# A change to a kernel

A Trainium2 kernel in raw Bass. Each change is traced through the code before it is run; then its result is given, and at the end why.

## The inputs

From the reference program:

~~~python
D_MODEL = 1024
BATCH = 1
SEQ = 512
DEPTH = 2
GRID_W = 64
CTX_LEN = 256
N_MIXERS = 2
N_FNET_LAYERS = (DEPTH + 1) // 2
N_RWKV_LAYERS = DEPTH // 2
N_VRES_LAYERS = N_RWKV_LAYERS - 1
FNET_GROUPS = 4
FNET_GROUP_DIM = D_MODEL // FNET_GROUPS
HEAD_SIZE = 64
N_HEADS = D_MODEL // HEAD_SIZE
D_DECAY_LORA = 64
D_AAA_LORA = 64
D_MV_LORA = 32
D_GATE_LORA = 128
N_DIRS = 2
N_EXPERTS = 16
D_EXPERT = 1024
CAPACITY_FACTOR = 2
NORM_EPS = 1e-6
LNX_EPS = 64e-5
HEAD_DIM = 64
N_GROUP_HEADS = 4
GROUP_WIDTH = N_GROUP_HEADS * HEAD_DIM
MIX_WIDTH = 4 * GROUP_WIDTH
MLA_Q_RANK = 256
MLA_KV_RANK = 128
MLA_NOPE = 64
MLA_ROPE = 32
MLA_V = 64
SWA_KV_HEADS = 2
SWA_WINDOW = 128
IDX_HEADS = 8
IDX_DIM = 32
DSA_TOPK = 256
FOX_HEADS = 4
D_FF = 4 * D_MODEL
ROPE_THETA = 10000.0
Q_BLOCK = 128
EPS = 1e-6
IN_WIDTH = sum(IN_SPLITS)
_drawn_inputs = setup_inputs
def setup_inputs(seed=0):
    out = dict(first_inputs(seed))
    for name, value in second_inputs(seed + 1).items():
        if name != "x":
            out[name + "_2"] = value
    return out
def setup_inputs(seed=0):
    import zlib
    import numpy as np
    out = dict(_drawn_inputs(seed))
    spreads = {}
    factors = {'ada_b': 3.033,
     'fnet_bo': 7.535,
     'rw_w1': 3.38,
     'rw_w2': 3.361,
     'rw_lnx_b': 8.0,
     'mla_q_norm_2': 8.0,
     'mla_kv_norm_2': 5.794,
     'swa_sinks_2': 8.0,
     'fox_b_f_2': 3.88}
    for name, (base, spread) in spreads.items():
        noise = np.random.default_rng([zlib.crc32(name.encode()), seed]).standard_normal(out[name].shape)
        drawn = base * np.exp(spread * noise) if base else spread * noise
        out[name] = __import__('jax').numpy.asarray(drawn.astype(out[name].dtype))
    for name, factor in factors.items():
        out[name] = (out[name] * factor).astype(out[name].dtype)
    return out
~~~

## The kernel

This version passes the check below. Parts that the changes do not touch are left out, as marked.

~~~python
import concourse.bass as bass
from concourse import mybir
from contextlib import ExitStack, contextmanager
import itertools
import math
import numpy as np
D = 1024
KT = D // 128
NX, NC = 512, 256
NE = 16
CAPX, CAPC = 2 * NX // NE, 2 * NC // NE
FILL = CAPX + CAPC
HALF = 512
RING = 3
ADA_SLABS, FNET_SLABS, EXPERT_SLABS, RWKV_SLABS, LAYER_SLABS = 12, 3, 6, 9, 24
# ... lines 16 to 20 left out
HEADS = 4
# ... lines 22 to 26 left out
_n = 0
# ... lines 28 to 33 left out
_n = 0
# ... lines 35 to 42 left out
_n = 0
# ... lines 44 to 48 left out
FN = {}
_n = 0
for _name, _w in [("C", 2 * 129), ("S", 2 * 128), ("cx", 2 * 257), ("cc", 129), ("sx", 2 * 255), ("sc", 127), ("alt", 386), ("w128", 1024)]:
    FN[_name] = (_n, _n + _w)
# ... lines 53 to 163 left out
AT_BANK, AT_FREE = {}, {}
# ... lines 165 to 180 left out
        self.order, self.last = order, 0
    def next(self, *name):
        at = place_in(self.order, name)
        n, self.last = at - self.last, at
        assert n > 0, name
        return n
    def one(self, *name):
        n = self.next(*name)
        assert n == 1, name
        return n
    def rest(self):
        n, self.last = len(self.order) - self.last, 0
# ... lines 193 to 197 left out
    def at(self, more=0):
# ... lines 199 to 211 left out
}
XS_BANK = {"xs0": 2, "xs1": 3, "xsc0": 0, "xsc1": 1}
# ... lines 214 to 222 stand in the diff
    True: {
        "g0x": (4, "dve", "ys0", 1), "g0c": (5, "dve", "ys0", 1), "u0x": (2, "dve", "sc1", 1), "u0c": (3, "dve", "sc1", 1),
# ... lines 225 to 244 left out
class Side:
# ... lines 246 to 250 left out
        self.first = False
    def add(self, name):
        self.t[name].n += 1
        return 1
# ... lines 255 to 270 left out
    def slot(self):
        name = self.source()
        return self.t[name].n % RING + (RING if name == "more" else 0)
    def landed(self):
        turn = self.t[self.source()]
        v = 16 * (turn.n // RING + 1)
        for i, per in turn.loops:
            v = i * (16 * per // RING) + v
        return v
    def next_slab(self):
        at = self.slot()
        self.t[self.source()].n += 1
        return (self.K.first_ring if self.first else self.K.ring)[at]
    @contextmanager
    def loop(self, name, turns):
        first = {k: t.n for k, t in self.t.items()}
# ... lines 287 to 297 left out
def build(nc, slabs_d, vecs_d, tabs1_d, tabs2_d, aux_d, lora_d, x_d, ctx_d, out_d, kv_d):
# ... lines 299 to 303 left out
    with stack:
        def sb(name, shape):
            return stack.enter_context(nc.sbuf_tensor(name, shape, f32))
        def sem(name):
            return stack.enter_context(nc.semaphore(name))
        ring = [sb(f"ring{s}", [128, KT, HALF]) for s in range(RING)]
        resx, resc = sb("resx", [128, KT, NX]), sb("resc", [128, KT, NC])
        hx, hc = sb("hx", [128, KT, NX]), sb("hc", [128, KT, NC])
        vecs, tabs1 = sb("vecs_sb", [128, NVEC]), sb("tabs1_sb", [128, NTAB1])
        mod = sb("mod", [128, 2, 6, KT, 2])
# ... lines 314 to 316 left out
        work = sb("work", [128, WORK])
        PB = stack.enter_context(nc.psum_tensor("bank", [128, 8, 512], f32))
        P = [PB[:, i, :] for i in range(8)]
        slab_loaded = [sem(f"slab_loaded{s}") for s in range(2 * RING)]
# ... lines 321 to 324 left out
        norm_dve, norm_act, norm_pe, norm_pool = (sem(n) for n in ("norm_dve", "norm_act", "norm_pe", "norm_pool"))
# ... lines 326 to 333 left out
        ad_pe, ad_dve, ad_act, x_loaded, context_loaded, waves_loaded = (sem(n) for n in ("ad_pe", "ad_dve", "ad_act", "x_loaded", "context_loaded", "waves_loaded"))
        rt_pe, rt_dve, rt_act, places_loaded = (sem(n) for n in ("rt_pe", "rt_dve", "rt_act", "places_loaded"))
        xs_filled, xs_drained, xs_drained_act = (sem(n) for n in ("xs_filled", "xs_drained", "xs_drained_act"))
        slab_used, filled, drained, fed, mix_used = (sem(n) for n in ("slab_used", "filled", "drained", "fed", "mix_used"))
        asked, answered, tables_loaded, aux_loaded, stored = (sem(n) for n in ("asked", "answered", "tables_loaded", "aux_loaded", "stored"))
# ... lines 339 to 341 left out
        def vec(name):
            return vecs[:, VEC[name][0]:VEC[name][1]]
# ... lines 344 to 353 left out
        def flat(t):
            return t[:, :, :].rearrange("p a b -> p (a b)")
        ident, ones, headones = tab("ident"), tab("ones"), tab("headones")
# ... lines 357 to 361 left out
        rwp = vec("rwp").rearrange("p (q j) -> p q j", q=KT + 1)
        router = vec("router").rearrange("p (l k e) -> p l k e", l=2, k=KT)
        layer2 = vec("layer2").rearrange("p (l j) -> p l j", l=2)
        segx = (resx, hx, NX, 0)
        segc = (resc, hc, NC, 1)
        sqx, sqc = cut(work, 0, KT, NX), cut(work, KT * NX, KT, NC)
        rstd = cut(work, KT * (NX + NC), NX + NC)
# ... lines 369 to 376 stand in the diff
        AO, o = cut(work, o, 3, 4 * 128), o + 12 * 128
# ... lines 378 to 381 left out
        w128, o = cut(work, o, D), o + D
        assert o <= 16384
        ux, uc = cut(work, 16384, KT, NX), cut(work, 16384 + KT * NX, KT, NC)
        wsum = [cut(work, 16384 + 4096 * q, 8, HALF) for q in range(2)]
        o = 16384 + 8192
        nyq, o = cut(work, o, KT, 2), o + 2 * KT
        ghalf, o = cut(work, o, KT, 2), o + 2 * KT
        ngate, o = cut(work, o, KT, 2), o + 2 * KT
# ... lines 390 to 399 left out
        slot, o = cut(work, o, 768), o + 768
# ... lines 401 to 412 left out
        index = stack.enter_context(nc.sbuf_tensor("index", [128, 2], mybir.dt.uint32))
# ... lines 414 to 418 left out
        token_places = flat(pickx)
        best, best_place = slot[0:48, 0:CAPX], slot[0:48, CAPX:2 * CAPX]
        places_x, gates_x, places_c, gates_c = (slot[:, 2 * CAPX + NE // 2 * q:2 * CAPX + NE // 2 * (q + 1)] for q in range(4))
        before = KT * (NX + NC) + NX + NC
        wide_router, before = cut(work, before, 2, KT, 32), before + 2 * KT * 32
# ... lines 424 to 430 stand in the diff
        sum_rows = htok[:, 2:6, :]
        assert o - 2 * D <= WORK - RING * KT * HALF
        xsTc = cut(left, 0, KT, 2 * CAPC)
        gactc, hidc = cut(expert_rows, 0, 2, HALF // 2), expert_rows[:, HALF:HALF + HALF // 2]
        hidTc, o = cut(work, o, KT, 2 * CAPC), o + KT * 2 * CAPC
        putc, o = cut(work, o, NC), o + NC
        ysc, o = cut(work, o, 2, HALF // 2), o + HALF
# ... lines 438 to 442 left out
        K.ring = ring + [cut(work, WORK - (RING - q) * KT * HALF, KT, HALF) for q in range(RING)]
# ... lines 444 to 529 left out
        S, o = cut(work, o, HEADS, NX), o + HEADS * NX
# ... lines 531 to 535 left out
        of, rows_b = o2, {}
# ... lines 537 to 567 left out
        spread, o = cut(tabs1, o, 256), o + 256
# ... lines 569 to 604 left out
        def ex_count(order, l, i, name, first=0):
# ... lines 606 to 616 left out
        def rt_done(engine, name):
            order, count = {"pe": (RT_PE, rt_pe), "dve": (RT_DVE, rt_dve), "act": (RT_ACT, rt_act)}[engine]
            return count, place_in(order, (name,))
# ... lines 620 to 650 left out
        def level_banks(kind, g):
            b = {"H": (0, 4), "HT": (2, 6), "last": (2, 0)}[kind][g]
# ... lines 653 to 656 left out
        FIRST_PRE = (P[6], P[7]), (P[4], P[5])
        lv_dve, lv_act, lv_pool = (sem(n) for n in ("lv_dve", "lv_act", "lv_pool"))
# ... lines 659 to 669 stand in the diff
                at = n % (2 * RING)
                sp.dma_start(K.ring[at].rearrange("p a b -> p (a b)") if at >= RING else flat(ring[at]), slabs_d[first]).then_inc(slab_loaded[at], 16)
            def load_first(n, first):
                at = (n - ADA_SLABS - FNET_SLABS) % (2 * RING)
                sp.dma_start(K.first_ring[at].rearrange("p a b -> p (a b)") if at > RING else flat(K.first_ring[at]), slabs_d[first]).then_inc(slab_loaded[at], 16)
            def single(first, last, apart):
                for n in range(first, last):
                    sp.wait_ge(slab_used, n + 1 - apart)
                    load(n + RING)
            def experts(l, first, apart):
                others = {1: ("act", "g0"), 3: ("dve", "hid0"), 5: ("act", "g1"), 7: ("dve", "hid1"), 10: ("dve", "ys0"), 11: ("dve", "ys1")}
                def pair(i, last=False):
                    by_pe = 0
                    for q in range(12):
# ... lines 684 to 689 left out
                        else:
                            by_pe += 1
                            sp.wait_ge(slab_used, i * 6 + (first - apart + by_pe))
# ... lines 693 to 697 left out
                pair(NE // 2 - 1, True)
            for n in range(RING):
                load(n)
            e0 = ADA_SLABS + FNET_SLABS + LATE_SLABS
            m0 = e0 + NE * EXPERT_SLABS
            r0 = m0 + LATEST_SLABS
            e1 = r0 + RWKV_SLABS
# ... lines 705 to 724 stand in the diff
            sp.wait_ge(*rt_done("dve", "rows"))
            sp.dma_start(token_places, tabs1_d[:, TAB1["places"][0]:TAB1["places"][1]]).then_inc(places_loaded, 16)
            for n in range(f0, e0):
                sp.wait_ge(slab_used, n + 1)
                if n == f0 + RING:
                    sp.wait_ge(gathered, 32)
                load_first(n + 2 * RING, n + 2 * RING)
# ... lines 732 to 760 left out
            sp.wait_ge(slab_used, r0 + 7 - 48)
# ... lines 762 to 771 left out
        def _(pe):
# ... lines 773 to 793 left out
            def kept_warm(b, n, width=512):
                for _ in range(n):
                    pe.matmul(b[:, 0:width], ident, tabs1[:, 0:width], start=True, stop=True)
# ... lines 797 to 807 left out
            def dense(segs, first=None, again=None):
                pe.wait_ge(slab_loaded[me.slot()], me.landed())
# ... lines 810 to 820 left out
                pe.drain().then_inc(slab_used, 1)
# ... lines 822 to 827 left out
            ad = Steps(AD_PE)
            pe.wait_ge(tables_loaded, 32)
            def ada_slab(n):
                pe.wait_ge(slab_loaded[me.slot()], me.landed())
                w = me.next_slab()
                q = n % 4
                for k in range(KT):
                    for g in range(4):
                        m = mm(P[7][32 * g:32 * g + 32, 128 * q:128 * q + 128], cs[:, k, :], w[:, k, 128 * g:128 * g + 128], k, KT)
                if q == 3:
                    m.then_inc(ad_pe, ad.one("summed", n // 4))
                pe.drain().then_inc(slab_used, 1)
            def ada_turned(g):
                pe.wait_ge(*ad_done("act", "copied", g))
# ... lines 842 to 848 stand in the diff
                w = me.next_slab()
                bank, q = (P[4], n) if n < 4 else (P[5], n - 4) if n < 6 else (P[2], n - 6) if n < 10 else (P[4], n - 10)
# ... lines 851 to 855 left out
                pe.drain().then_inc(slab_used, 1)
# ... lines 857 to 867 left out
            m.then_inc(ad_pe, ad.one("sums"))
# ... lines 869 to 871 left out
            pe.wait_ge(fed, me.next("fed"))
# ... lines 873 to 885 stand in the diff
                        pe.wait_ge(drained, me.reused())
                    b = me.next_bank()
                    name, wide_ = ("S", 128) if part is AO else ("C", 129)
                    for q in range(2):
                        for k in range(2):
                            kt = 4 * pair + 2 * q + k
                            if i == 0:
                                shifted(kt)
                            if i == 4:
# ... lines 895 to 911 stand in the diff
                mm(b[0:n, 0:257], of(AN)[0:2, :], fn("alt")[0:2, 0:257], 0, 3)
# ... lines 913 to 916 left out
            for g in range(4):
                for part in range(2):
# ... lines 919 to 923 left out
                    else:
                        mm(b[:, 0:255], AO[:, 0, 128 * g:128 * g + 128], fn("sx", 0, 255), 0, 2)
                        mm(b[:, 0:255], AO[0:127, 1, 128 * g:128 * g + 128], fn("sx", 1, 255)[0:127, :], 1, 2)
# ... lines 927 to 942 stand in the diff
            def raw_logits(tiles):
                pe.wait_ge(norm_dve, me.t["nd"].at(max(tiles) + 1))
                for h, b, n, j in ((resx, P[4], NX, 0), (resc, P[5], NC, 1)):
                    for k in tiles:
                        s = 32 * (k % 4)
# ... lines 948 to 963 stand in the diff
                    b = me.next_bank()
                    n = 386 if part == 0 else 382
# ... lines 966 to 972 stand in the diff
            added_squares(1, [(sqx, P[6], NX), (sqc, P[7], NC)])
            raw_logits(range(4, KT)).then_inc(rt_pe, rt.one("raw"))
# ... lines 975 to 977 left out
            def first_routing():
# ... lines 979 to 994 left out
                m.then_inc(rt_pe, rt.one("root"))
                pe.wait_ge(*rt_done("dve", "rows"))
                for tt in range(6):
                    m = mm(P[5][:, tt * NE:(tt + 1) * NE], expert_strips[:, tt * 128:(tt + 1) * 128], tab("strips"), 0, 1)
                m.then_inc(rt_pe, rt.one("logits"))
                for j in range(4, 6):
                    token_rows(j)
                pe.wait_ge(*rt_done("dve", "soft"))
# ... lines 1003 to 1009 left out
                m.then_inc(rt_pe, rt.one("gates"))
# ... lines 1011 to 1015 left out
                pe.wait_ge(*rt_done("dve", "best"))
                def spread(b, at, rows, count, table, places):
# ... lines 1018 to 1022 left out
                spread(P[7], 0, of_x, CAPX, best_place, x_places)
                spread(P[7], 32, of_c, CAPC, best_place, c_places).then_inc(rt_pe, rt.one("index"))
                spread(P[6], 8, of_x, CAPX, best, x_places)
# ... lines 1026 to 1032 stand in the diff
                else:
                    second_routing()
# ... lines 1035 to 1073 left out
            def first_experts_or_second(l, ctx):
                me.doubled = True
                def slab():
                    pe.wait_ge(slab_loaded[me.slot()], me.landed())
# ... lines 1078 to 1090 left out
                def experts(i, by_dma=False):
                    def bank(name):
                        b, engine, step, before = EX_BANK["last" if ctx and not by_dma and name[0] == "s" else ctx][name]
# ... lines 1094 to 1180 left out
                    for half in range(2):
# ... lines 1182 to 1194 left out
                        if ctx:
                            ba, bb = bank(f"sc{half}a"), bank(f"sc{half}b")
                            for c in range(2):
                                for q, b in ((0, ba), (1, bb)):
                                    rows = slice(64 * q, 64 * q + 64)
# ... lines 1200 to 1256 left out
            def banks(p, *name, after=()):
# ... lines 1258 to 1260 left out
                for engine in ("dve", "act", "pool"):
                    order = {"dve": RK_DVE, "act": RK_ACT, "pool": RK_POOL}[engine]
                    last = max(((-step[1], place_in(order, step[2:])) for step in list(after) + freed if step[0] == engine), default=None)
# ... lines 1264 to 1529 left out
            with me.loop("layer", 2) as l:
# ... lines 1531 to 1746 left out
                for c in range(2):
# ... lines 1748 to 1754 left out
                    for j in range(4):
                        pe.wait_ge(slab_loaded[me.slot()], me.landed())
# ... lines 1757 to 1766 left out
        def _(act):
            me = Side(act, K)
            t = me.t
            def tile_square(k, segs, wait=True):
                if wait:
                    act.wait_ge(norm_dve, me.next("nd"))
                for res, sq in segs:
                    m = act.activation(sq[:, k, :], res[:, k, :], ACT.Square)
                m.then_inc(norm_act, me.add("na"))
            def tile_squares(segs, wait=True):
                for k in range(KT):
                    tile_square(k, segs, wait)
# ... lines 1779 to 1792 left out
            both = [(resx, sqx), (resc, sqc)]
            act.wait_ge(tables_loaded, 32)
            act.wait_ge(fed, 1)
            act.activation(cs[:, :, 0:2], vec("c").rearrange("p (k j) -> p k j", j=2), ACT.Silu)
            act.drain().then_inc(answered, me.add("answered"))
            act.preload_act_table_set("natural_log_exp_and_others")
# ... lines 1799 to 1805 stand in the diff
                    tile_square(k + 4 * half, [(resx, sqx0)], wait=False)
            act.wait_ge(*ad_done("pe", "sums"))
            for at, b, n in ((0, P[4], NX), (NX, P[5], NC)):
                act.activation(rstd[:, at:at + n], b[:, 0:n], ACT.Ln, bias=tiny, scale=1.0 / D)
            act.drain()
            act.activation(rstd[:, :], rstd[:, :], ACT.Exp, scale=-0.5).then_inc(norm_act, me.add("na"))
            ada_copied(0)
            act.wait_ge(*ad_done("dve", "mod", 0))
            for k in range(KT):
                act.activation(hx[:, k, 0:256], hx[:, k, 0:256], ACT.Identity, bias=mod[:, 0, 0, k, 0:1], scale=ghalf[:, k, 0:1])
                act.activation(hx[:, k, 257:512], hx[:, k, 257:512], ACT.Copy, scale=ghalf[:, k, 0:1]).then_inc(norm_act, me.add("na"))
            me.t["nd"].n += KT
            ada_copied(1)
            act.wait_ge(asked, me.next("asked"))
            for k in range(KT):
# ... lines 1821 to 1828 stand in the diff
                act.activation(late[first // LATE_SLABS][:, first % LATE_SLABS:first % LATE_SLABS + n, :].rearrange("p a b -> p (a b)"), bank[:, 0:128 * n], ACT.Copy).then_inc(late_copied, 1)
            def first_routing():
                rt = Steps(RT_ACT)
                act.wait_ge(*rt_done("pe", "root"))
                act.activation(token_root, P[6][:, 0:6 * NE].rearrange("p (t e) -> p t e", e=NE)[:, :, 0], ACT.Copy)
                act.drain().then_inc(rt_act, rt.one("root"))
                def token_rows(j):
                    tt, half = divmod(j, 2)
                    act.wait_ge(tok_filled, j + 1)
                    act.activation(htok[:, tt, 512 * half:512 * half + 512], P[j % 4][:, :], ACT.Copy, scale=token_root[:, tt:tt + 1]).then_inc(tok_drained, 1)
                for j in range(3):
                    token_rows(j)
                act.wait_ge(*rt_done("dve", "less"))
                act.activation(aff, aff, ACT.Exp).then_inc(rt_act, rt.one("exp"))
# ... lines 1843 to 1858 left out
            def second_routing():
                l, tiles = 1, 4
                act.wait_ge(asked, me.next("asked"))
# ... lines 1862 to 1864 left out
                for j in range(2 * tiles):
                    tt, half = divmod(j, 2)
                    act.wait_ge(tok_filled, 12 * l + j + 1)
                    act.activation(htok[:, tt, 512 * half:512 * half + 512], P[1 + j % 4][:, :], ACT.Copy).then_inc(tok_drained, 1)
# ... lines 1869 to 1933 left out
            def copied(p, dst, src, *name, scale=1.0):
# ... lines 1935 to 1949 left out
            def key_factors(p, d):
                pair = p + 1 if d == 0 else p
# ... lines 1952 to 2114 left out
            with me.loop("layer", 2) as l:
# ... lines 2116 to 2120 left out
                def copied(dst, src, *name, scale=1.0):
# ... lines 2122 to 2221 left out
            for k in range(KT):
                act.wait_ge(norm_dve, me.next("nd"))
                act.dma_start(out_d[128 * k:128 * k + 128, :], hx[:, k, :]).then_inc(stored, 16)
            act.wait_ge(stored, 16 * KT)
        @block.vector
        def _(v):
# ... lines 2228 to 2231 left out
            def tt(out, a, b, op):
                v.tensor_tensor(out, a, b, op)
# ... lines 2234 to 2240 left out
            def bc(x, *shape):
                return x.to_broadcast(list(shape))
# ... lines 2243 to 2258 left out
            ad = Steps(AD_DVE)
            v.wait_ge(context_loaded, 16)
            tt(sqc0, resc[:, :, :], resc[:, :, :], ALU.mult)
            v.drain()
            v.tensor_tensor(sqc0[:, 0:4, :], sqc0[:, 0:4, :], sqc0[:, 4:8, :], ALU.add).then_inc(ad_dve, ad.one("context"))
            for k in range(4):
                v.wait_ge(norm_act, 2 * k + 2)
                v.tensor_tensor(sqx0[:, k, :], sqx0[:, k, :], sqx0[:, k + 4, :], ALU.add).then_inc(ad_dve, ad.one("added", k))
# ... lines 2267 to 2278 stand in the diff
                tt(mods[:, 16 * g:16 * g + 16, :], P[6][:, :].rearrange("p (q r) -> p q r", r=32)[:, :, 0:2],
                   bc(vec("ada_b")[:, 16 * g:16 * g + 16].unsqueeze(2), 128, 16, 2), ALU.add)
                v.drain()
            def gained(j):
                m = mod[:, 0, 3 * j + 1, :, :]
                return v.scalar_tensor_tensor(m, m, 1.0, bc(norm_g[:, 0, j, :].unsqueeze(2), 128, KT, 2), ALU.add, ALU.mult)
            modulation(0)
            gained(0)
# ... lines 2287 to 2293 stand in the diff
            tt(nyq, nyq, mod[:, 0, 0, :, :], ALU.add)
            for k in range(KT):
                v.tensor_scalar(hc[:, k, 0:128], hc[:, k, 0:128], ghalf[:, k, 1:2], mod[:, 0, 0, k, 1:2], ALU.mult, ALU.add)
                v.tensor_scalar(hc[:, k, 129:256], hc[:, k, 129:256], ghalf[:, k, 1:2], None, ALU.mult).then_inc(norm_dve, me.add("nd"))
            me.first_bank()
            me.width = 6
            for pair in range(2):
                for _, _, n, part, j in FN_TILES:
                    v.wait_ge(filled, me.next("filled"))
                    b = me.next_bank()
                    w = 256 if part is AO else 258
# ... lines 2305 to 2314 stand in the diff
            for g in range(4):
                for dst, n in ((FE, 386), (FO, 382)):
                    v.wait_ge(filled, me.next("filled"))
                    b = me.next_bank()
                    v.tensor_copy(dst[:, g, :], b[:, 0:n]).then_inc(drained, 1)
# ... lines 2320 to 2333 stand in the diff
            for f in range(KT):
                if f == 4:
                    v.wait_ge(*rt_done("pe", "spread"))
# ... lines 2337 to 2342 stand in the diff
                    for res, n, j, at in ((resx, NX, 0, 0), (resc, NC, 1, (257, 255)[part])):
                        half = n // 2
                        first, last = res[:, f, part:half + 1 - part], res[:, f, n - 1:half:-1]
                        near = b[:, at:at + half + 1 - 2 * part]
                        far = near[:, 1:half] if part == 0 else near
                        v.scalar_tensor_tensor(first, near, mod[:, 0, 2, f, j:j + 1], first, ALU.mult, ALU.add)
# ... lines 2349 to 2353 left out
            def first_routing():
                me.t["na"].n += KT + 1
                v.wait_ge(norm_act, me.t["na"].at())
                v.wait_ge(*rt_done("pe", "raw"))
                v.tensor_tensor(expert_strips[:, 0:NX], P[4][:, :], rstd[:, 0:NX], ALU.mult)
                v.tensor_tensor(expert_strips[:, NX:768], P[5][:, 0:NC], rstd[:, NX:768], ALU.mult).then_inc(rt_dve, rt.one("rows"))
                v.memset(left[0:48, 0:NX], -1.0)
                v.wait_ge(*rt_done("pe", "logits"))
# ... lines 2362 to 2365 left out
                v.tensor_tensor(aff, aff, bc(amax.unsqueeze(2), 128, 6, NE), ALU.subtract).then_inc(rt_dve, rt.one("less"))
                v.wait_ge(*rt_done("act", "exp"))
# ... lines 2368 to 2371 left out
                v.tensor_tensor(aff, aff, bc(amax.unsqueeze(2), 128, 6, NE), ALU.mult).then_inc(rt_dve, rt.one("soft"))
                v.wait_ge(*rt_done("pe", "gates"))
# ... lines 2374 to 2376 left out
                for n in range(CAPX // 8):
                    rows = slice(0, 48 if n < CAPC // 8 else NE)
# ... lines 2379 to 2385 left out
                v.tensor_copy(best_place[32:48, 0:CAPC], best_index[32:48, 0:CAPC]).then_inc(rt_dve, rt.one("best"))
                v.wait_ge(*rt_done("pe", "index"))
                v.tensor_copy(index_x[:, :], P[7][:, 0:8])
                v.tensor_scalar(index_c[:, :], P[7][0:2 * CAPC, 32:40], float(NX), None, ALU.add).then_inc(rt_dve, rt.one("index"))
# ... lines 2390 to 2394 left out
                v.tensor_copy(index_kept[:, :], P[6][0:CAPX, 16:16 + NE]).then_inc(rt_dve, rt.one("tables"))
# ... lines 2396 to 2509 left out
                            v.scalar_tensor_tensor(resx[:, f, :], P[EX_BANK["last" if ctx else False][f"sx{f}"][0]][:, :], mod[:, l, 5, f, 0:1], resx[:, f, :], ALU.mult, ALU.add).then_inc(ex_drained, 1)
# ... lines 2511 to 2603 left out
                v.tensor_tensor(by_halves(XT, g), level_banks("last", g),
                                bc(eye2.unsqueeze(1).unsqueeze(1), 128, 2, 3, CH), ALU.add).then_inc(lv_dve, 1)
# ... lines 2606 to 2678 left out
                v.tensor_tensor(Bc[d][:, cs_, :], p3, bc(ETd[d][:, cs_].unsqueeze(2), 128, GC, CH), ALU.mult).then_inc(rk_dve, rk.one("bc", d, b))
# ... lines 2680 to 2817 left out
            with me.loop("layer", 2) as l:
# ... lines 2819 to 2979 left out
                v.tensor_tensor(h_t["t4"], h_t["t2"], hx[:, 4:8, 0:256], ALU.subtract).then_inc(ff_turned, 1)
# ... lines 2981 to 3000 left out
                for c in range(2):
# ... lines 3002 to 3014 left out
                    for j in range(4):
                        near, far = slice(0, 256), slice(256, 512)
                        combined(12 * c + 8 + j, lambda: plus(resx[:, 2 * j, near], c11, resx[:, 2 * j, near]))
                        for k, half, part in ((2 * j, far, c12), (2 * j + 1, near, c21), (2 * j + 1, far, c22)):
                            m = plus(resx[:, k, half], part, resx[:, k, half])
                            if c and half == far:
# ... lines 3021 to 3023 left out
            scaled([(resx, hx, NX, 0)], rstd2, lambda k, j: vec("final2")[:, k:k + 1])
        @block.gpsimd
# ... lines 3026 to 3040 stand in the diff
                pool.wait_ge(slab_loaded[me.slot()], me.landed())
                w = me.next_slab()
# ... lines 3043 to 3051 stand in the diff
                        pool.drain()
# ... lines 3053 to 3059 left out
            def rows_in(i):
# ... lines 3061 to 3064 left out
                pool.indirect_dma_start(rowsx, None, rows_d, bass.IndirectOffsetOnAxis(index[:, 0:1], 0)).then_inc(gathered, 16)
                pool.indirect_dma_start(rowsc, None, rows_d, bass.IndirectOffsetOnAxis(index[0:2 * CAPC, 1:2], 0)).then_inc(gathered, 16)
            pool.wait_ge(*rt_done("dve", "index"))
# ... lines 3068 to 3071 left out
            pool.wait_ge(*rt_done("dve", "tables"))
            with pool.Fori(0, NE // 2 - 1) as i:
# ... lines 3074 to 3080 left out
                for e in range(2):
                    rows = slice(CAPX * e, CAPX * e + CAPX)
# ... lines 3083 to 3087 left out
            def late_biases(first, n, j):
                rows, m = mods[:, first:first + n, :], mod[:, 1, 3 * j + 1, :, :]
# ... lines 3090 to 3144 left out
            for p in range(KT):
                for d in range(2):
                    before = p - 1 if d == 0 else p
# ... lines 3148 to 3157 left out
            with me.loop("layer", 2) as l:
                me.t["slab"].n += 8
                def sums(a, s1, s2, s3, s4):
                    pool.tensor_tensor(s3, a["a11"], a["a21"], ALU.subtract).then_inc(ff_pool, 1)
                    pool.tensor_tensor(s1, a["a21"], a["a22"], ALU.add).then_inc(ff_pool, 1)
                    pool.drain()
                    pool.tensor_tensor(s2, s1, a["a11"], ALU.subtract).then_inc(ff_pool, 1)
                    pool.drain()
                    pool.tensor_tensor(s4, a["a12"], s2, ALU.subtract).then_inc(ff_pool, 1)
                def half_sums(a, half):
# ... lines 3168 to 3171 left out
                    a11, a12, a21, a22 = (a[name][:, cut_, :] for name in ("a11", "a12", "a21", "a22"))
# ... lines 3173 to 3214 left out
def shape_tables():
# ... lines 3216 to 3240 left out
        half = d // 2
# ... lines 3242 to 3259 left out
    first = np.zeros((128, 4096))
    def put(name, a, w):
        lo = FN[name][0]
        for j, at in enumerate(range(0, a.shape[0], 128)):
# ... lines 3264 to 3269 left out
    for name, T, at in (("x", 512, 0), ("c", 256, 257)):
        half = T // 2
# ... lines 3272 to 3277 left out
def lay_out(i):
# ... lines 3279 to 3283 left out
    def add(w):
        nonlocal n
        k, cols = w.shape
        for c in range(0, cols, 512):
            part = w[:, c:c + 512]
            slabs[n].reshape(128, 8, 512)[:, 0:k // 128, 0:part.shape[1]] = part.reshape(k // 128, 128, -1).transpose(1, 0, 2)
            n += 1
    def moe(l):
        nonlocal n
        for e in range(0, NE, 2):
# ... lines 3294 to 3302 left out
                halves("moe_wu", h)
            first = n
# ... lines 3305 to 3319 stand in the diff
    add(np.concatenate([g["rw_w1"][0, 0], g["rw_w1"][0, 1], g["rw_a1"][0, 1], g["rw_a1"][0, 0], g["rw_g1"][0]], 1))
    for w in ("rw_wk", "rw_wv", "rw_wr"):
# ... lines 3322 to 3359 left out
    def rows(v):
# ... lines 3361 to 3389 left out
~~~

## The check

Each version is built for the chip and then run in the instruction-level simulator with its race detector on. The run must end, and the outputs must be finite and agree with the reference within bounds. A version can fail by a data race, a semaphore race, a deadlock, NaN or inf, wrong values, a read of memory that it has not written, or a refusal by the build. The simulator fills memory that was never written with NaN and refuses most reads of bytes that still belong to an earlier tile. The race detector takes semaphore waits and drains, with what follows from them, as order. Queue order serves between TensorE's matmuls and transposes, except in the row-tile case below; on another engine it does not order a compute instruction's write after an earlier compute instruction's read, whatever the distance. It also counts as data races, when nothing orders them, two engines on one PSUM bank and 32-partition quadrant, reads included; two matmuls from different row tiles of one tiling mode into one bank and quadrant; and two Pool instructions in which different Q7 cores both read or both write the same 16 partitions, the cores being counted from each operand's start partition. A wait on an engine's compute instruction covers its earlier compute instructions. Most reads of SBUF or PSUM bytes last written under another tensor's name are refused, padding included.

## Change 1, to the kernel above

~~~diff
--- before.py
+++ after.py
@@ -214,9 +214,9 @@
 AD_PE = [("sums",)] + [(_n, _g) for _g in range(3) for _n in ("summed", "turned")]
 AD_DVE = [("context",)] + [("added", _k) for _k in range(4)] + [("folded",)] + [("mod", _g) for _g in range(3)]
 AD_ACT = [("copied", _g) for _g in range(3)]
-FRONT = ["a0", "a1", "a2", "a3", "a4", "a5", "w0", "w1", "a6", "a7", "a8", "a9", "tables", "a10", "a11"]
+FRONT = ["a0", "a1", "a2", "a3", "w0", "w1", "a4", "a5", "a6", "a7", "a8", "a9", "a10", "a11", "tables"]
 RT_PE = [(_n,) for _n in ("shift", "spread", "raw", "root", "logits", "gates", "index", "tables")]
-RT_DVE = [(_n,) for _n in ("shift", "router", "spread", "rows", "less", "soft", "best", "index", "tables")]
+RT_DVE = [(_n,) for _n in ("shift", "spread", "router", "rows", "less", "soft", "best", "index", "tables")]
 RT_ACT = [(_n,) for _n in ("root", "exp")]
 EX_ACT = ["g0", "g1", "T0", "T1"]
 EX_BANK = {
@@ -369,8 +369,8 @@
         sqx0, sqc0 = cut(work, 8192, KT, NX), cut(work, 8192 + KT * NX, KT, NC)
         sqx3 = cut(work, 8192, KT, NX)
         gate_bias = cut(work, WORK - 2 * KT, KT, 2)
-        waves = work[:, 0:FN["S"][1]]
-        adarow = work[:, 1024:1024 + ADA_SLABS * 128]
+        tables = work[:, 0:KT * HALF]
+        adarow = [work[:, at:at + HALF] for at in (KT * HALF, KT * HALF + HALF, 2 * KT * HALF - HALF)]
         cs = cut(work, WORK - 2 * KT - KT * 32, KT, 32)
         o = 8192
         AE, o = cut(work, o, 3, 4 * 129), o + 12 * 129
@@ -424,7 +424,7 @@
         logit_shift, before = cut(work, before, 6, NE), before + 6 * NE
         less_shift, before = work[0:NE, before:before + 2], before + 2
         token_root, before = cut(work, before, 6), before + 6
-        assert before <= 8192
+        assert before <= 8192 - HALF
         expert_strips = expert_rows
         sums_d = kv_d[1, 0:KT].rearrange("q p t -> (q p t)").rearrange("(n d) -> n d", d=D)
         all_rows_d = kv_d[:, :].rearrange("l q p t -> (l q p t)").rearrange("(n d) -> n d", d=D)
@@ -659,11 +659,13 @@
         block = stack.enter_context(nc.Block())
         @block.sync
         def _(sp):
+            sp.dma_start(resx[:, :, :], x_d.rearrange("(k p) t -> p k t", p=128)).then_inc(x_loaded, 16)
             sp.dma_start(vecs[:, :], vecs_d).then_inc(tables_loaded, 16)
+            sp.dma_start(resc[:, :, :], ctx_d.rearrange("(k p) t -> p k t", p=128)).then_inc(context_loaded, 16)
             sp.dma_start(tabs1[:, :], tabs1_d[:, 0:NTAB1]).then_inc(tables_loaded, 16)
-            sp.dma_start(resx[:, :, :], x_d.rearrange("(k p) t -> p k t", p=128)).then_inc(x_loaded, 16)
-            sp.dma_start(resc[:, :, :], ctx_d.rearrange("(k p) t -> p k t", p=128)).then_inc(context_loaded, 16)
-            sp.dma_start(waves, slabs_d[FRONT.index("tables")][:, 0:FN["S"][1]]).then_inc(waves_loaded, 16)
+            def load_tables(first, last):
+                sp.dma_start(tables[:, first:last], slabs_d[FRONT.index("tables")][:, first:last]).then_inc(waves_loaded, 16)
+            load_tables(0, FN["S"][1])
             def load(n, first=None):
                 sp.dma_start(flat(ring[n % RING]), slabs_d[n] if first is None else slabs_d[first]).then_inc(slab_loaded[n % RING], 16)
             def load_six(n, first):
@@ -705,20 +707,27 @@
             l0 = e1 + NE * EXPERT_SLABS
             f0 = ADA_SLABS + FNET_SLABS
             used = 0
-            for n in range(f0 - RING):
-                if FRONT[n] in ("w0", "w1"):
-                    sp.wait_ge(norm_pool, 2 + int(FRONT[n][1]))
+            for n in range(RING, f0):
+                before = FRONT[n - RING]
+                if before in ("w0", "w1"):
+                    sp.wait_ge(norm_pool, 1 + int(before[1]))
                 else:
                     used += 1
                     sp.wait_ge(slab_used, used)
-                load(n + RING)
+                if FRONT[n] == "tables":
+                    sp.dma_start(ring[n % RING][:, 0, 0:4], slabs_d[n][:, 0:4]).then_inc(slab_loaded[n % RING], 16)
+                else:
+                    load(n)
+                if FRONT[n] == "a3":
+                    load_tables(FN["S"][1], FN["w128"][1])
             sp.wait_ge(*rt_done("pe", "shift"))
             load_first(f0 + RING, f0 + RING)
-            sp.wait_ge(norm_pool, 4)
-            for n in range(f0 - RING, f0):
+            for n in range(f0, f0 + RING - 1):
                 used += 1
                 sp.wait_ge(slab_used, used)
-                load(n + RING)
+                load(n)
+            sp.wait_ge(slab_loaded[RING - 1], 16 * (f0 // RING))
+            load(f0 + RING - 1)
             sp.wait_ge(*rt_done("pe", "raw"))
             load_first(f0 + RING + 1, f0 + RING + 1)
             load_first(f0 + RING + 2, f0 + RING + 2)
@@ -842,7 +851,7 @@
                 if g:
                     pe.wait_ge(*ad_done("dve", "mod", g - 1))
                 for q in range(4):
-                    m = pe.transpose(P[6][:, 128 * q:128 * q + 128], adarow[:, (4 * g + q) * 128:(4 * g + q + 1) * 128], ident)
+                    m = pe.transpose(P[6][:, 128 * q:128 * q + 128], adarow[g][:, q * 128:(q + 1) * 128], ident)
                 m.then_inc(ad_pe, ad.one("turned", g))
             def late_slab(n):
                 pe.wait_ge(slab_loaded[me.slot()], me.landed())
@@ -873,13 +882,13 @@
             for n in range(4):
                 ada_slab(n)
             ada_turned(0)
+            kept_warm(P[0], 4)
             me.first_bank()
             me.width = 6
             pe.wait_ge(waves_loaded, 16)
             def fn(name, a=None, n=None):
                 lo, hi = FN[name]
-                whole = waves if name in "CS" else tables
-                return whole[:, lo:hi] if a is None else whole[:, lo + a * n:lo + (a + 1) * n]
+                return tables[:, lo:hi] if a is None else tables[:, lo + a * n:lo + (a + 1) * n]
             for pair in range(2):
                 for i, (src, at, n, part, _) in enumerate(FN_TILES):
                     if me.reuses():
@@ -895,17 +904,8 @@
                                 scaled(kt)
                             m = mm(b[0:n, wide_ * q:wide_ * (q + 1)], src[:, kt, at:at + n], fn(name, k, wide_), k, 2)
                     m.then_inc(filled, me.add("filled"))
-                for n in (4, 5) if pair == 0 else ():
-                    ada_slab(n)
-            me.t["slab"].n += 2
-            ada_slab(6)
-            ada_slab(7)
             pe.wait_ge(fed, me.next("fed"))
-            ada_turned(1)
-            ada_slab(8)
-            ada_slab(9)
-            pe.wait_ge(slab_loaded[me.slot()], me.landed())
-            tables = flat(me.next_slab())
+            pe.wait_ge(waves_loaded, 32)
             pe.wait_ge(drained, me.first_bank())
             def even(b, of):
                 n = 128 if of(AE[:, 0, :]).free_size() == 128 else 4
@@ -927,16 +927,16 @@
                         mm(b[:, 255:382], AO[0:127, 2, 128 * g:128 * g + 128], fn("sc")[0:127, :], 0, 1).then_inc(filled, me.add("filled"))
             pe.wait_ge(drained, me.reused())
             even(me.next_bank(), lambda a: a.rearrange("p (g f) -> p g f", g=4)[:, :, 128])
-            pe.drain().then_inc(slab_used, 1)
-            ada_slab(10)
-            ada_slab(11)
+            me.t["slab"].n += 2
+            for n in range(4, 8):
+                ada_slab(n)
+            ada_turned(1)
             rt = Steps(RT_PE)
             pe.wait_ge(drained, me.t["filled"].at(-3))
             pe.wait_ge(*ad_done("dve", "mod", 1))
             for k in range(KT):
                 m = mm(P[5][0:NE, 0:2], router[:, 0, k, :], mod[:, 0, 3, k, :], k, KT)
             m.then_inc(rt_pe, rt.one("shift"))
-            ada_turned(2)
             pe.wait_ge(fed, me.next("fed"))
             pe.wait_ge(drained, me.first_bank())
             me.width = 4
@@ -948,16 +948,20 @@
                         m = pe.matmul(b[s:s + 32, 0:n], wide_router[:, j, k, :], h[:, k, :], start=(k < 4), stop=(k >= 4))
                 return m
             for f in range(KT):
+                if f < 4:
+                    ada_slab(8 + f)
+                if f == 5:
+                    ada_turned(2)
                 if f == 2:
                     pe.wait_ge(*rt_done("dve", "shift"))
                     for j in range(2):
                         m = mm(P[5][:, 16 + NE * j:16 + NE * j + NE], less_shift[:, j:j + 1].to_broadcast([NE, 128]), ident[0:NE, 0:NE], 0, 1)
                     m.then_inc(rt_pe, rt.one("spread"))
                 if f == 6:
-                    pe.wait_ge(*rt_done("dve", "spread"))
+                    pe.wait_ge(*rt_done("dve", "router"))
                     raw_logits(range(4))
                 if f % 4 == 0:
-                    pe.wait_ge(norm_pool, 4)
+                    pe.wait_ge(norm_pool, 3)
                 for part in range(2):
                     if me.reuses():
                         pe.wait_ge(drained, me.reused())
@@ -966,7 +970,8 @@
                     for g in range(4):
                         m = mm(b[:, 0:n], wsum[part][:, 4 * (f // 4) + g, 128 * (f % 4):128 * (f % 4) + 128], (FE, FO)[part][:, g, :], g, 5 - part)
                         if f == 4 and part == 1 and g == 0:
-                            m.then_inc(slab_used, 2)
+                            me.t["slab"].n += 1
+                            m.then_inc(slab_used, 3)
                     if part == 0:
                         m = mm(b[:, 0:n], w128[0:4, 128 * f:128 * f + 128], FM[0:4, :], 4, 5)
                     m.then_inc(filled, me.add("filled"))
@@ -1026,7 +1031,7 @@
                 spread(P[6], 40, of_c, CAPC, best, c_places)
                 mm(P[6][0:CAPX, 16:16 + NE], best_place[of_x, :], ident[of_x, of_x], 0, 1).then_inc(rt_pe, rt.one("tables"))
                 pe.wait_ge(tok_drained, 12)
-                kept_warm(P[1], 4)
+                kept_warm(P[1], 8)
             def moe(l, ctx):
                 if ctx:
                     first_routing()
@@ -1799,7 +1804,7 @@
             ad = Steps(AD_ACT)
             def ada_copied(g):
                 act.wait_ge(*ad_done("pe", "summed", g))
-                act.activation(adarow[:, 512 * g:512 * g + 512], P[7][:, :], ACT.Copy).then_inc(ad_act, ad.one("copied", g))
+                act.activation(adarow[g], P[7][:, :], ACT.Copy).then_inc(ad_act, ad.one("copied", g))
             act.wait_ge(x_loaded, 16)
             for k in range(4):
                 for half in range(2):
@@ -1821,8 +1826,10 @@
                 act.activation(resx[:, k, :], resx[:, k, :], ACT.Identity, bias=gate_bias[:, k, 0:1])
                 act.activation(resc[:, k, :], resc[:, k, :], ACT.Identity, bias=gate_bias[:, k, 1:2])
             act.drain().then_inc(answered, me.add("answered"))
-            ada_copied(2)
-            tile_squares(both)
+            for k in range(KT):
+                if k == 3:
+                    ada_copied(2)
+                tile_square(k, both)
             root(rstd, [(P[6], NX), (P[7], NC)])
             def late_copy(bank, first, n, summed):
                 act.wait_ge(late_summed, summed)
@@ -2267,12 +2274,17 @@
             v.wait_ge(norm_act, KT + 1)
             tt(ux, resx[:, :, :], bc(rstd[:, 0:NX].unsqueeze(1), 128, KT, NX), ALU.mult)
             v.drain()
-            half = NX // 2
-            near, far = ux[:, :, 1:half], ux[:, :, NX - 1:half:-1]
-            tt(hx[:, :, 1:half], near, far, ALU.add)
-            tt(hx[:, :, half + 1:NX], near, far, ALU.subtract)
-            tt(hx[:, :, 0:1], ux[:, :, 0:1], ux[:, :, 0:1], ALU.add)
-            v.tensor_tensor(nyq[:, :, 0:1], ux[:, :, half:half + 1], ux[:, :, half:half + 1], ALU.add).then_inc(ad_dve, ad.one("folded"))
+            tt(uc, resc[:, :, :], bc(rstd[:, NX:NX + NC].unsqueeze(1), 128, KT, NC), ALU.mult)
+            for u, h, n, j in ((ux, hx, NX, 0), (uc, hc, NC, 1)):
+                if j:
+                    v.drain()
+                half = n // 2
+                near, far = u[:, :, 1:half], u[:, :, n - 1:half:-1]
+                tt(h[:, :, 1:half], near, far, ALU.add)
+                tt(h[:, :, half + 1:n], near, far, ALU.subtract)
+                tt(h[:, :, 0:1], u[:, :, 0:1], u[:, :, 0:1], ALU.add)
+                m = v.tensor_tensor(nyq[:, :, j:j + 1], u[:, :, half:half + 1], u[:, :, half:half + 1], ALU.add)
+            m.then_inc(ad_dve, ad.one("folded"))
             def modulation(g):
                 v.wait_ge(*ad_done("pe", "turned", g))
                 v.wait_ge(tables_loaded, 32)
@@ -2287,7 +2299,6 @@
             v.drain()
             v.tensor_scalar(ghalf, mod[:, 0, 1, :, :], 0.5, None, ALU.mult).then_inc(ad_dve, ad.one("mod", 0))
             v.drain()
-            v.wait_ge(norm_pool, 1)
             me.t["na"].n += 1 + 2 * KT
             tt(nyq, nyq, ghalf, ALU.mult)
             v.drain()
@@ -2305,10 +2316,6 @@
                     dst = part[0:n, w * pair:w * pair + w] if j is None else part[0:n, j, w * pair:w * pair + w]
                     v.tensor_copy(dst, b[0:n, 0:w]).then_inc(drained, 1)
             v.drain().then_inc(fed, me.add("fed"))
-            modulation(1)
-            tt(gate_bias, bc(vec("fnet_bo").unsqueeze(2), 128, KT, 2), mod[:, 0, 2, :, :], ALU.mult)
-            v.tensor_scalar(ngate, mod[:, 0, 2, :, :], -1.0, None, ALU.mult).then_inc(ad_dve, ad.one("mod", 1))
-            v.drain().then_inc(asked, me.add("asked"))
             rt = Steps(RT_DVE)
             v.memset(wide_router[:, :, :, :], 0.0)
             me.first_bank()
@@ -2320,14 +2327,12 @@
             v.wait_ge(filled, me.next("filled"))
             v.tensor_copy(FM[0:4, :], me.next_bank()[0:4, 0:386]).then_inc(drained, 1)
             v.drain().then_inc(fed, me.add("fed"))
+            modulation(1)
+            tt(gate_bias, bc(vec("fnet_bo").unsqueeze(2), 128, KT, 2), mod[:, 0, 2, :, :], ALU.mult)
+            v.tensor_scalar(ngate, mod[:, 0, 2, :, :], -1.0, None, ALU.mult).then_inc(ad_dve, ad.one("mod", 1))
+            v.drain().then_inc(asked, me.add("asked"))
             v.wait_ge(*rt_done("pe", "shift"))
             v.tensor_copy(less_shift, P[5][0:NE, 0:2]).then_inc(rt_dve, rt.one("shift"))
-            modulation(2)
-            gained(1).then_inc(ad_dve, ad.one("mod", 2))
-            v.drain()
-            for j in range(2):
-                m = v.tensor_tensor(wide_router[:, j, :, 0:NE], router[:, 0, :, :], bc(mod[:, 0, 4, :, j:j + 1], 128, KT, NE), ALU.mult)
-            m.then_inc(rt_dve, rt.one("router"))
             me.first_bank()
             me.width = 4
             v.wait_ge(answered, me.next("answered"))
@@ -2337,6 +2342,13 @@
                     for j, lo, hi in ((0, 0, 4), (1, 4, 6)):
                         m = v.tensor_copy(logit_shift[:, lo:hi, :], bc(P[5][:, 16 + NE * j:16 + NE * j + NE].unsqueeze(1), 128, hi - lo, NE))
                     m.then_inc(rt_dve, rt.one("spread"))
+                if f == 5:
+                    modulation(2)
+                    gained(1).then_inc(ad_dve, ad.one("mod", 2))
+                    v.drain()
+                    for j in range(2):
+                        m = v.tensor_tensor(wide_router[:, j, :, 0:NE], router[:, 0, :, :], bc(mod[:, 0, 4, :, j:j + 1], 128, KT, NE), ALU.mult)
+                    m.then_inc(rt_dve, rt.one("router"))
                 for part in range(2):
                     v.wait_ge(filled, me.next("filled"))
                     b = me.next_bank()
@@ -3026,15 +3038,6 @@
         def _(pool):
             me = Side(pool, K)
             pool.wait_ge(norm_act, KT + 1)
-            pool.tensor_tensor(uc, resc[:, :, :], rstd[:, NX:NX + NC].unsqueeze(1).to_broadcast([128, KT, NC]), ALU.mult)
-            pool.drain()
-            half = NC // 2
-            near, far = uc[:, :, 1:half], uc[:, :, NC - 1:half:-1]
-            pool.tensor_tensor(hc[:, :, 1:half], near, far, ALU.add)
-            pool.tensor_tensor(hc[:, :, half + 1:NC], near, far, ALU.subtract)
-            pool.tensor_tensor(hc[:, :, 0:1], uc[:, :, 0:1], uc[:, :, 0:1], ALU.add)
-            pool.tensor_tensor(nyq[:, :, 1:2], uc[:, :, half:half + 1], uc[:, :, half:half + 1], ALU.add).then_inc(norm_pool, 1)
-            pool.drain()
             pool.wait_ge(*ad_done("dve", "folded"))
             me.t["slab"].n = FRONT.index("w0")
             for half in range(2):
@@ -3043,9 +3046,8 @@
                 pool.tensor_tensor(wsum[0][:, 4 * half:4 * half + 4, :], w[:, 0:4, :], w[:, 4:8, :], ALU.add)
                 pool.tensor_tensor(wsum[1][:, 4 * half:4 * half + 4, :], w[:, 0:4, :], w[:, 4:8, :], ALU.subtract)
                 pool.drain().then_inc(norm_pool, 1)
-            me.t["slab"].n = FRONT.index("tables")
-            pool.wait_ge(slab_loaded[me.slot()], me.landed())
-            pool.tensor_copy(w128[0:4, :], flat(me.next_slab())[0:4, FN["w128"][0]:FN["w128"][1]]).then_inc(norm_pool, 1)
+            pool.wait_ge(waves_loaded, 32)
+            pool.tensor_copy(w128[0:4, :], tables[0:4, FN["w128"][0]:FN["w128"][1]]).then_inc(norm_pool, 1)
             def squares_summed(tiles, parts):
                 for k in tiles:
                     if k > 1:
@@ -3305,15 +3307,14 @@
             halves("moe_wd", 0)
             halves("moe_wd", 1)
             slabs[[first + 1, first + 2]] = slabs[[first + 2, first + 1]]
-    add(g["ada_w"][0][:, 0:6 * HALF])
+    add(g["ada_w"][0][:, 0:4 * HALF])
     wo = g["fnet_wo"][0].reshape(4, 256, D)
     far = np.concatenate([np.zeros((4, 1, D), f), wo[:, 255:128:-1]], 1)
     add(np.concatenate([wo[:, 0:128].reshape(512, D), far.reshape(512, D)], 0))
-    add(g["ada_w"][0][:, 6 * HALF:10 * HALF])
+    add(g["ada_w"][0][:, 4 * HALF:])
     slabs[n] = fnet
     slabs[n][0:4, FN["w128"][0]:FN["w128"][1]] = wo[:, 128]
     n += 1
-    add(g["ada_w"][0][:, 10 * HALF:])
     add(g["ada_w"][1][:, 0:LATE_SLABS * HALF])
     moe(0)
     add(g["ada_w"][1][:, LATE_SLABS * HALF:])
~~~

### Trace

1. The diff, hunk by hunk.
- `FRONT` becomes a0-a3, w0, w1, a4-a11, tables (15 entries). `RT_DVE` swaps "router" and "spread".
- `waves` becomes `tables = work[:, 0:4096]`. `adarow` becomes three 512-wide pieces at 4096, 4608 and 7680.
- The router scratch bound drops to 7680.
- SP: x and vecs come first; the tables arrive in two DMAs on `waves_loaded`; the front loop, a 4-column stub load and the f0 loads are rewritten.
- PE: `adarow[g]`, four warm matmuls, `fn` from `tables`, ada slabs 4-7 after `even`, slabs 8-11 and `ada_turned(2)` inside the output loop, `norm_pool` 4 to 3, and `slab_used` += 3 at f == 4.
- ACT: `ada_copied(2)` at k == 3 of the squares.
- DVE: takes the context fold from Pool; `modulation(1)` and `modulation(2)` move later.
- Pool: loses the context fold; w128 is read from `tables`.
- Host: slab order follows `FRONT`.

2. Host order. `add(ada_w[:, 0:4*HALF])` gives slabs 0-3, `add` of the 1024-wide wo gives 4 and 5, `4*HALF:` of a 12-slab matrix gives 6-13, and fnet is 14. Each index equals its `FRONT` index. The total stays 15 = f0.

3. SP front loop, RING = 3, slot n%3. Slabs 0-2 are preloaded.
- n=3: before a0, used 1, loads a3, then `load_tables(FN["S"][1], FN["w128"][1])`.
- n=4,5,6: used 2,3,4, loading w0, w1, a4.
- n=7: before w0, `norm_pool` >= 1; n=8: before w1, >= 2.
- n=9..13: before a4..a8, used 5..9.
- n=14: before a9, used 10, stub into slot 2.
PE drains increment `slab_used` once per ada slab, so the tenth is a9. Slabs a0-a3 give 4, a4-a7 give 8, a8 and a9 give 10. Pool's first increments are now the w halves, since the fold's increment is removed. That matches `1 + int(before[1])`.

4. Loads n = 15,16 for f0..f0+1: used 11 and 12, after a10 (index 12, slot 0) and a11 (index 13, slot 1). Slots 15%3 = 0 and 16%3 = 1 match. Then load 17 into slot 2 needs the stub landed: `slab_loaded[2] >= 16*(15//3) = 80`. Slot 2 loads are n = 2,5,8,11,14, five of them, so 80 is the stub itself. Nobody reads the stub. a9 (index 11) was drained before it. The wait is full and orders the two DMAs.

5. PE slab turns. After a0-a3 n = 4. After `even`, `+= 2` gives 6; slabs 4-7 take n = 6..9, which are a4-a7. `ada_slab(8+f)` for f = 0..3 takes 10..13, a8-a11. At f == 4, `+= 1` gives 15. Slab_used totals: 12 by ada, then 3 at f == 4, so 15. Before, it was 12 plus 1 for tables plus 2 = 15. Consistent with the later waits `slab_used, n+1` for n from f0 = 15: the 16th follows a late slab.
Pool's `w` slot: `FRONT.index("w0")` = 4, slots 1 and 2; landed 16*(4//3+1) = 32. Correct, as slot 1 receives 1 then 4.

6. Is there a deadlock from w0 and w1? Pool waits "folded", which DVE signals after norm_act KT+1; DVE needs no slab for it. w0 load needs used 2, from PE a0 and a1. PE reaches a4 only after the FN_TILES, needing DVE's copies, which need mod 0 and hc. n=7 (a5) waits on Pool. No cycle.
At f=0 PE runs `ada_slab(8)`, index 10, loaded when used = 6 (before a5, index 7): ok. a11, index 13, needs used 9, that is a8; ok.

7. Bank 7 and adarow. ada_slab(4..7) writes P[7]; group 0 was copied by ACT before `ada_turned(0)` on PE waits `copied 0`. Groups 8-11 follow `ada_turned(1)`, which waits `copied 1`. Squares use P[6] and P[7] in `added_squares` after the loop; `ada_turned(2)` at f = 5 waits `copied 2`.
P[6]: `ada_turned(2)` waits `mod 1`; fine. `kept_warm(P[0], 4)` writes P[0]; the rstd sums used P[4] and P[5] only. The FN tiles write it next on PE with `start`, no reader of it between. `me.width = 6` uses banks 0-5, so P[6] and P[7] are outside.

8. ACT/PE cross wait. ACT: `asked`, then the biases, `answered`, then squares k = 0..2, `ada_copied(2)`, then k = 3 on. `tile_square(k, both)` waits `nd` for tile k, from DVE's combine at f = k. PE at f=5 `ada_turned(2)` waits copied 2, needing squares 0..2, tiles f = 0..2, which PE issued. DVE at f = 5 runs `modulation(2)`, waiting `turned 2`, which PE issues at f = 5 after f = 4's fill. At f = 4 DVE waits `spread`, issued by PE at f = 2, which waits rt "shift" from DVE, before its loop. ok. PE with width 4 at f = 5 reuses banks drained by DVE at f = 3; ok.
DVE order: shift, spread at f = 4, router at f = 5: matches `RT_DVE`. PE f = 6 waits router, and `raw_logits(range(4))` needs nd to 4: done. P[5]: spread is read by DVE at f = 4 before, and router's wait covers it.
`turned 2` overwrites P[6] while the squares? `added_squares(1, ...)` writes P[6] after the loop; does it follow DVE's mod 2 read? PE's f=6 router wait covers modulation(2), earlier on DVE. Good. P[7] read by ACT's copy is covered by `copied 2`.

9. asked/fed ordering. DVE: fed after AN copies, then AE/AO evens filled, FE/FO, FM, fed, `modulation(1)`, asked. PE: fed, then even, then slabs 4-7, `ada_turned(1)` waiting `copied 1` and `mod 0`. ACT runs `ada_copied(1)` before asked. The `fed` wait at the second place follows. "mod 1" waited by PE precedes shift matmul into P[5]; `drained ... at(-3)` covers bank 5 of width 6? Filled in that phase: some left-out count, 9 or so with the FM tile; unprinted bank start. Phase fills: 8 parts, last `even` = 9 with width 6, banks 0-5,0-2. Bank 5 is the sixth of nine; at(-3) is the sixth. Closed, and `mod 1` on DVE now follows all drains anyway.

10. `tables` memory. Are columns 0:4096 and 4096:5120 free at load time? work 0:KT*NX is `sqx`, written by ACT squares in the loop at f = 0 (after `nd`). sqx k tile occupies 512k; `sqc` 4096 + 256k, to 6144. `rstd` 6144-6912; wide_router 6912-7424; logit_shift to 7520; less_shift 7522; token_root 7528 <= 7680. adarow[2] 7680-8192 is clear; AE starts at 8192.
adarow[0] 4096-4608 and [1] 4608-5120 coincide with sqc k = 0..3. ACT writes sqc after asked, after mod 1, after turned 1. adarow[0] was read by turned 0, before. That write-after-read is covered via DVE's `mod 1` and `asked`.
sqx over tables: ACT's square k = 0 follows `nd` from DVE, after filled f=0, after PE's table reads. Pool's w128 copy reads tables[0:4, lo:hi]: FN offsets: C 258, S 514, cx 1028, cc 1157, sx 1667, sc 1794, alt 2180, w128 3204. That is sqx k = 4..6. Write at k = 4 needs f = 4, after PE's `norm_pool` 3 at f = 0. Good. Formerly at 0:514 only.

11. Does `load_tables(514, 3204)` overwrite something? sqx0 is at 8192. No earlier writer of 0:4096 shows. `waves_loaded` 16 with two DMAs in flight: can the second's increments help reach 16 before the first has landed? SP issues the second after `slab_used >= 1`, then a load of a3; no wait on `waves_loaded`. Per DMA the Trainium skill's DMA page says an increment counts engines that finish independently, and that two in-flight DMAs sharing one semaphore let a wait be met by the other's increments; it asks for one semaphore per in-flight slot.

12. Follow that. PE's chain to `pe.wait_ge(waves_loaded, 16)` waits on `tables_loaded`, `ad_dve`, `answered`, `fed`, `slab_loaded`, `copied 0`; none of these waits on the first tables DMA. SP's second issue hangs on `slab_used >= 1`, which PE gives after a0, before PE's own wait at 16. So the second DMA may be in flight while PE waits for 16, with the first's increments unordered to the second's. Could a0's arrival order it? The same page's strongly-ordered rule makes a0's full count on all 16 engines imply earlier writes of those engines landed, which favours the chip. The check, however, counts only semaphore waits and drains as order, and no wait covers the first DMA's completion. The counts `tables_loaded, 32` and `gathered, 32` wait for the total of two DMAs; here 16 is a partial count with two possible sources.

13. Remaining places. The DVE fold: uc at 20480-22528 lies under wsum (16384-24576), yet Pool waits "folded", whose increment sits on the last DVE read. `nyq` is now DVE alone, with drains before `tt(nyq, nyq, ghalf)`. resc is covered by `context_loaded`.

14. Weighing. Slab turns, banks, overlays and engine cycles close. The one fault met is the partial wait at 16 on `waves_loaded`, fed by two DMAs that no wait separates; it arises in the static order regardless of data. Forecast: a semaphore race at PE's first tables wait, with a pass possible only if the detector credits queue order between the two DMAs.

Verdict before the run: it fails with a semaphore race (chance of passing: 24 in 100).

### Result

The version passed the check. It also gave the right result on a Trainium2 chip.

## Why change 1 passed

A near version failed with a data race:

~~~text
RaceCondition: Single-core race (core 0)
READ(ring1) without proper synchronization with prior op WRITE(ring1) that updates slab_loaded1 to 48, but this READ only waited on slab_loaded1 >= 32. The prior op is SDMA packets on HWDGE queue of SP (qSPDynamicHW) engines 0,1,2,3,4,5,6,7,8,9,10,11,12,13,14,15 (#13 on engine 0).
Prior Instruction I-70 :  SP DMACopy wait:S[norm_pool]>=1 out=[dt.float32@ring1_set:[[4096, 128], [1, 4096]]] in=[dt.float32@slabs_set+3670016:[[4096, 128], [1, 4096]]] queue=qSPDynamicHW mode=Copy oob_is_err=True cce_op=AluOpType.bypass single_packet=False ant_dge_precooked=True  update:S[slab_loaded1]+=16
[cut]
~~~

From that version to this one:

~~~diff
--- before.py
+++ after.py
@@ -371,5 +371,5 @@
         gate_bias = cut(work, WORK - 2 * KT, KT, 2)
         tables = work[:, 0:KT * HALF]
-        adarow = work[:, KT * HALF:KT * HALF + ADA_SLABS * 128]
+        adarow = [work[:, at:at + HALF] for at in (KT * HALF, KT * HALF + HALF, 2 * KT * HALF - HALF)]
         cs = cut(work, WORK - 2 * KT - KT * 32, KT, 32)
         o = 8192
@@ -425,5 +425,5 @@
         less_shift, before = work[0:NE, before:before + 2], before + 2
         token_root, before = cut(work, before, 6), before + 6
-        assert before <= 8192
+        assert before <= 8192 - HALF
         expert_strips = expert_rows
         sums_d = kv_d[1, 0:KT].rearrange("q p t -> (q p t)").rearrange("(n d) -> n d", d=D)
@@ -852,5 +852,5 @@
                     pe.wait_ge(*ad_done("dve", "mod", g - 1))
                 for q in range(4):
-                    m = pe.transpose(P[6][:, 128 * q:128 * q + 128], adarow[:, (4 * g + q) * 128:(4 * g + q + 1) * 128], ident)
+                    m = pe.transpose(P[6][:, 128 * q:128 * q + 128], adarow[g][:, q * 128:(q + 1) * 128], ident)
                 m.then_inc(ad_pe, ad.one("turned", g))
             def late_slab(n):
@@ -928,4 +928,5 @@
             pe.wait_ge(drained, me.reused())
             even(me.next_bank(), lambda a: a.rearrange("p (g f) -> p g f", g=4)[:, :, 128])
+            me.t["slab"].n += 2
             for n in range(4, 8):
                 ada_slab(n)
@@ -1804,5 +1805,5 @@
             def ada_copied(g):
                 act.wait_ge(*ad_done("pe", "summed", g))
-                act.activation(adarow[:, 512 * g:512 * g + 512], P[7][:, :], ACT.Copy).then_inc(ad_act, ad.one("copied", g))
+                act.activation(adarow[g], P[7][:, :], ACT.Copy).then_inc(ad_act, ad.one("copied", g))
             act.wait_ge(x_loaded, 16)
             for k in range(4):
~~~

Two places carry the risk.

The near version's message fits the missing `me.t["slab"].n += 2`. Pool consumes w0 and w1 (indices 4 and 5), so PE must skip them. Without the skip, `ada_slab(4)` takes index 4: slot 1, threshold 16*(4//3+1) = 32. The named write is the load after `norm_pool` >= 1, n = 7 (a5), raising `slab_loaded1` to 48. The reader is PE, although the message is cut: Pool's own read of slot 1 ends before the `norm_pool` increment that this load waits for. With the skip, a4 is index 6 (slot 0, 48) and a5 index 7 (slot 1, 48).

The forecast's place, `pe.wait_ge(waves_loaded, 16)`, also holds. SP issues the first tables DMA before slab 0; both span 128 partitions, hence 16 engines. The Trainium skill's DMA page makes each semaphore increment a strongly ordered write, landing after that engine's earlier writes. PE waits for slab 0's full 16, then drains into `slab_used`; SP waits for that before the second tables DMA. The first DMA's 16 increments have therefore landed before the second is issued.

The near diff also moves `adarow[2]` to 7680. At 5120 it would overlap `sqc` tiles 4 and 5, and tile 4's square is not shown waiting for `ada_turned(2)`; not run separately.

The trace in hindsight. Step 12 went wrong. It stated the strongly-ordered argument, then dropped it: "The check, however, counts only semaphore waits and drains as order". The check also takes "what follows from them". The printed chain is `load_tables(0, FN["S"][1])` ahead of slab 0's load, PE's `slab_loaded` wait, `pe.drain().then_inc(slab_used, 1)`, and SP's `slab_used` wait before the second call. Together they make a missing direct wait on `waves_loaded` harmless. Step 12's "no wait covers the first DMA's completion" and "with the first's increments unordered to the second's" are false. The second DMA may indeed be in flight at PE's wait, but the first has landed by then.

Step 11's warning about a shared semaphore applies to DMAs in flight together, which these two are not. Step 14 ranked this supposed fault as independent of data; the passing version does not have it.

Step 5 was right on the skip and its indices 6 to 9, the place where the near version broke. Step 10 gave the bounds of `adarow[2]` without asking which later square the old place would have met.

To carry over. When two DMAs share a semaphore and the first is awaited by a partial count, check whether a later DMA of the first's queue, on the same 16 engines, is awaited in full before the second is issued. When a ring's slab order changes, recount each consumer's index past the slabs that another engine takes.
